# A change to a kernel

A Trainium2 kernel in Tile for eight cores. Each change is traced through the code before it is run; then its result is given, and at the end why.

## The inputs

From the reference program:

~~~python
D_MODEL = 1024
BATCH = 1
SEQ = 1024
DEPTH = 1
GRID_W = 64
CTX_LEN = 256
FOURIER_WIDTH = D_MODEL // 2
FOURIER_GROUPS = 4
FOURIER_GROUP_DIM = FOURIER_WIDTH // FOURIER_GROUPS
LRU_WIDTH = D_MODEL
LRU_HEADS = 8
LRU_HEAD_DIM = LRU_WIDTH // LRU_HEADS
LRU_CONV_W = 4
LRU_C = 8.0
N_DIR = 2
D_FF = 2816
N_MOD = 6
RMS_EPS = 1e-6
IN_WIDTH = FOURIER_WIDTH + 2 * LRU_WIDTH + 2 * D_MODEL
kernel_name = "fourier_rglru_convffn_hybrid_dit"
_drawn_inputs = setup_float32
def setup_float32(seed: int = 0) -> dict:
    key = jax.random.key(0)
    ks = jax.random.split(key, 24)
    f32 = jnp.float32
    L, D, R, F = DEPTH, D_MODEL, LRU_WIDTH, FOURIER_WIDTH
    def nrm(k, shape, scale):
        return jax.random.normal(k, shape, f32) * scale
    a_target = jax.random.uniform(ks[12], (L, N_DIR, R), f32, 0.9, 0.999)
    sig = a_target ** (1.0 / LRU_C)
    lru_lambda = jnp.log(sig) - jnp.log1p(-sig)
    return {
        "x": nrm(ks[0], (BATCH, SEQ, D), 1.0),
        "c": nrm(ks[1], (BATCH, D), 1.0),
        "ctx": nrm(ks[2], (BATCH, CTX_LEN, D), 1.0),
        "c_ctx": nrm(ks[3], (D,), 1.0),
        "mod_w": nrm(ks[4], (L, D, N_MOD * D), 0.5 * D ** -0.5),
        "mod_b": nrm(ks[5], (L, N_MOD * D), 0.02),
        "norm1_g": 1.0 + nrm(ks[6], (L, D), 0.02),
        "norm2_g": 1.0 + nrm(ks[7], (L, D), 0.02),
        "w_in": nrm(ks[8], (L, D, IN_WIDTH), D ** -0.5),
        "lru_conv_w": nrm(ks[9], (L, LRU_CONV_W, R), LRU_CONV_W ** -0.5),
        "lru_conv_b": nrm(ks[10], (L, R), 0.02),
        "lru_ga_w": nrm(ks[11], (L, N_DIR, LRU_HEADS, LRU_HEAD_DIM, LRU_HEAD_DIM), LRU_HEAD_DIM ** -0.5),
        "lru_ga_b": nrm(ks[13], (L, N_DIR, R), 0.02),
        "lru_gx_w": nrm(ks[14], (L, N_DIR, LRU_HEADS, LRU_HEAD_DIM, LRU_HEAD_DIM), LRU_HEAD_DIM ** -0.5),
        "lru_gx_b": nrm(ks[15], (L, N_DIR, R), 0.02),
        "lru_lambda": lru_lambda,
        "w_fourier": nrm(ks[16], (L, F, D), F ** -0.5),
        "w_lru_out": nrm(ks[17], (L, R, D), R ** -0.5),
        "w_o": nrm(ks[18], (L, D, D), D ** -0.5),
        "ffn_w_up": nrm(ks[19], (L, D, 2 * D_FF), D ** -0.5),
        "ffn_conv_w": nrm(ks[20], (L, 3, 3, 2 * D_FF), 1.0 / 3.0),
        "ffn_conv_b": nrm(ks[21], (L, 2 * D_FF), 0.02),
        "ffn_w_down": nrm(ks[22], (L, D_FF, D), D_FF ** -0.5),
        "final_g": 1.0 + nrm(ks[23], (D,), 0.02),
    }
def setup_float32(seed=0):
    import zlib
    import numpy as np
    out = dict(_drawn_inputs(seed))
    spreads = {}
    factors = {'ctx': 2.944,
     'norm1_g': 6.526,
     'norm2_g': 8.0,
     'lru_ga_b': 8.0,
     'lru_gx_b': 8.0,
     'ffn_conv_b': 8.0,
     'final_g': 2.915}
    for name, (base, spread) in spreads.items():
        noise = np.random.default_rng([zlib.crc32(name.encode()), seed]).standard_normal(out[name].shape)
        drawn = base * np.exp(spread * noise) if base else spread * noise
        out[name] = __import__('jax').numpy.asarray(drawn.astype(out[name].dtype))
    for name, factor in factors.items():
        out[name] = (out[name] * factor).astype(out[name].dtype)
    return out
def setup_inputs():
    return {k: jnp.asarray(v).astype(jnp.bfloat16) for k, v in setup_float32(0).items()}
~~~

## The kernel

This version passes the check below. Parts that the changes do not touch are left out, as marked.

~~~python
import numpy as np
import concourse.bass as bass
from concourse import mybir
from concourse.libnrt import (
    PhysicalAddress,
    get_dma_mask_from_physical,
    logical_to_physical_core_id,
)
bf = mybir.dt.bfloat16
f32 = mybir.dt.float32
ACT = mybir.ActivationFunctionType
ALU = mybir.AluOpType
AX = mybir.AxisListType
M3 = ("core_a", "core_b", "hbm")
G8 = [list(range(8))]
EPS = 1e-6
def input_shard_spec():
    return {
        "c": (None, M3),
        "c_ctx": (M3,),
        "ctx": (None, M3, None),
        "mod_w": (None, M3, None),
# ... lines 23 to 53 left out
def kernel(tc, ins, outs):
# ... lines 55 to 60 left out
    pid = nc.sync.partition_id()
    from contextlib import ExitStack
    es2 = ExitStack()
    with ExitStack() as es:
        P = es.enter_context(tc.sbuf_pool(name="main", bufs=1))
        PS = es.enter_context(tc.psum_pool(name="ps", bufs=8))
        SH = {"wr": "S1", "wd1": "S1", "hTa": "S2", "wd0": "S2", "wo": "S4", "wdAB": "S4",
# ... lines 68 to 72 left out
        def T(shape, dt, name):
            return P.tile(shape, dt, name=name, tag=SH.get(name, name))
        def sm(dt=f32):
            return PS.tile([128, 512] if dt == f32 else [128, 1024], dt, name="bank", tag="bank")
        def big():
            return [sm(), sm()]
        DI = mybir.DependencyInfo(mybir.DependencyClass.Sync, mybir.DependencyReason.DATA)
        V, S, PE, GP = nc.vector, nc.scalar, nc.tensor, nc.gpsimd
        A = nc.scalar
        bulk = []
        LAG = 4
        def gate(inst, on):
            tc.add_manual_dep(inst.ins, on.ins.name, DI, reason="gate")
        def ld(o, i, eng=None, after=None, lag=0):
            d = (eng or nc.sync).dma_start(out=o, in_=i)
            if after is not None:
                gate(d, after)
            if lag:
                if len(bulk) >= lag:
                    gate(d, bulk[-lag])
                bulk.append(d)
            return d
        man = es.enter_context(ExitStack())
# ... lines 96 to 103 left out
        win = T([128, 8, 5, 128], bf, "win")
        ga = T([128, 2, 128], bf, "ga")
        gx = T([128, 2, 128], bf, "gx")
# ... lines 107 to 116 left out
        ld(misc[:], misc_d[:], A)
        ld(xown[0:64, :], xin[bass.ds(pid * 64, 64), :])
        ld(xown[64:128, :], xin[bass.ds(pid * 64 + 512, 64), :])
        ld(mw1[:], ins["mod_w"][0, :, 0:2048])
        ld(ctx[:], ins["ctx"][0])
        w_in = ins["w_in"][0].rearrange("(k p) n -> p k n", p=128)
        ld(win[:, :, 0, :], w_in[:, :, bass.ds(pid * 128 + 512, 128)])
        ld(parA[0:8, :], ins["norm1_g"][:].rearrange("a (k p) -> (a k) p", p=128))
        ld(parA[8:24, :], ins["mod_b"][0:1, 0:2048].rearrange("a (k p) -> (a k) p", p=128))
        ld(parA[24:28, :], ins["lru_conv_w"][0])
        ld(parA[28:29, :], ins["lru_conv_b"][:])
        ld(parA[29:31, :], ins["lru_ga_b"][0])
        ld(parA[31:33, :], ins["lru_gx_b"][0])
        ld(parA[33:35, :], ins["lru_lambda"][0])
        ld(ga[:], ins["lru_ga_w"][0, :, 0].rearrange("d i j -> i d j"))
        ld(gx[:], ins["lru_gx_w"][0, :, 0].rearrange("d i j -> i d j"))
        ident = misc[:, 0:128]
        i64 = misc[:, 128:192]
        pay1 = T([128, 32], f32, "pay1")
        pay1a = T([128, 8, 32], f32, "pay1a")
        hTa = T([128, 2, 8, 512], bf, "hTa")
        hcA = T([128, 8, 8, 32], bf, "hcT")
        zc = T([128, 259], bf, "zc")
        zx = T([128, 1027], bf, "zx")
        EO = T([128, 2, 512], bf, "EO")
        z512 = T([128, 128], bf, "z512")
        ccA = es2.enter_context(tc.collective(replica_groups=G8, shared_outs=[pay1a[:], hTa[:], hcA[:]], sems=4))
        for t_ in (zc, zx):
            n_ = t_.shape[1]
            V.memset(t_[:, 0:2], 0.0)
            V.memset(t_[:, n_ - 1:n_], 0.0)
# ... lines 148 to 160 left out
        E1 = EPS * 1024.0
        def warm(n):
            pw = sm()
            for _ in range(n):
                PE.matmul(pw[:], lhsT=ident, rhs=xown[:, 0:512], start=True, stop=True)
# ... lines 166 to 168 left out
        inc = ccA.remote_dma_broadcast_einops(pay1a[:], pay1[:], remote_sem=ccA.sems[0], repeat="R p f -> S p R f")
        ccA.wait_inc(ccA.sems[0], inc, acquire=[pay1a[:]])
        xn = T([128, 1024], bf, "xn2")
        V.tensor_scalar(xn[:], xown[:], st[:, 1:2], 32.0, ALU.mult, ALU.mult)
        xT = [sm(bf), sm(bf)]
        xnT = T([128, 2, 512], bf, "xnT")
        for kk in range(2):
# ... lines 176 to 179 left out
            trigH = ccA.last_trigger
            ccA.wait_inc(ccA.sems[1 + kk], inc, acquire=[hTa[:, kk]])
        warm(3)
        pA = sm(bf)
# ... lines 184 to 193 left out
        for k in range(8):
            PE.transpose(cT[:, 32 * k:32 * k + 32], ctx[:, 128 * k:128 * k + 128], ident[0:32, 0:32])
        cnT = T([128, 256], bf, "cnT")
        S.activation(cnT[:], cT[:, 0:256], ACT.Copy, scale=32.0)
        inc = ccA.remote_dma_broadcast_einops(hcA[:].rearrange("p r k t -> p r (k t)"), cnT[:], remote_sem=ccA.sems[3], repeat="R p f -> S p R f")
        ccA.wait_inc(ccA.sems[3], inc, acquire=[hcA[:]])
        es2.close()
        mw2 = T([128, 4096], bf, "mw2")
        wf = T([128, 4, 1024], bf, "wf")
        wr = T([128, 8, 1024], bf, "wr")
        wo = T([128, 8, 1024], bf, "wo")
        wup = T([128, 8, 2, 352], bf, "wup")
        fgb = T([128, 1024], bf, "fgb")
        ld(win[:, :, 1, :], w_in[:, :, bass.ds(pid // 2 * 128, 128)], after=trigH, lag=LAG)
        ld(win[:, :, 2, :], w_in[:, :, bass.ds(pid * 128 + 1536, 128)], lag=LAG)
        ld(win[:, :, 4, :], w_in[:, :, bass.ds(pid * 128 + 3584, 128)], lag=LAG)
        ld(win[:, :, 3, :], w_in[:, :, bass.ds(pid * 128 + 2560, 128)], lag=LAG)
        ld(chs[:], ch_d[bass.ds(pid % 2, 1)].rearrange("o p c -> (o p) c"))
        tkv = tok_d[:].rearrange("p (j s n) -> p j s n", j=4, s=2)
        cw = ins["ffn_conv_w"][0].rearrange("a b (g n) -> (a b) g n", g=2)
        cb = ins["ffn_conv_b"][0:1, :].rearrange("a (g n) -> (a g) n", g=2)
        o1, o2, o3 = pid * 352, pid * 352 + 256, pid * 352 + 320
        small = [
            (parF[63:71, :], ins["norm2_g"][:].rearrange("a (k p) -> (a k) p", p=128)),
            (parF[71:103, :], ins["mod_b"][0:1, 2048:6144].rearrange("a (k p) -> (a k) p", p=128)),
            (parF[36:45, :].rearrange("t (g p) -> t g p", g=2), cw[:, :, bass.ds(o2, 64)]),
            (parF[58:60, :], cb[:, bass.ds(o1 + 128, 128)]),
        ]
        for i in range(2):
            small.append((parF[18 * i:18 * i + 18, :], cw[:, :, bass.ds(o1 + 128 * i, 128)].rearrange("t g p -> (t g) p")))
        for c in range(2):
            small.append((parF[45:54, :].rearrange("t (c g p) -> t c g p", c=2, g=2)[:, c], cw[:, :, bass.ds(o3, 32)]))
# ... lines 226 to 229 left out
        def pop(n):
            for _ in range(n):
                if small:
                    o_, i_ = small.pop(0)
                    ld(o_, i_)
# ... lines 235 to 243 left out
        pop(99)
        wrv = ins["w_lru_out"][0].rearrange("(k p) d -> p k d", p=128)
        wov = ins["w_o"][0].rearrange("(k p) d -> p k d", p=128)
        for k in range(8):
            ld(wr[:, k, :], wrv[:, k, :], lag=LAG)
        for k in range(8):
            ld(wo[:, k, :], wov[:, k, :], lag=LAG)
        wu = ins["ffn_w_up"][0].rearrange("(k p) n -> p k n", p=128)
        for gv in range(2):
            for k in range(0, 8, 4):
                ld(wup[:, k:k + 4, gv, :], wu[:, k:k + 4, bass.ds(pid * 352 + 2816 * gv, 352)], lag=LAG)
        ld(fgb[:], ins["final_g"][:].partition_broadcast(128), lag=LAG)
        wdv = ins["ffn_w_down"][0].rearrange("(r n) d -> n r d", n=352)
        wd0 = T([128, 8, 1024], bf, "wd0")
        for r in range(8):
            ld(wd0[:, r], wdv[0:128, r], lag=LAG)
        spt = T([128, 6], f32, "spt")
        S.activation(spt[:, 0:2], pAT[:, 33:35], ACT.Abs)
        S.activation(spt[:, 0:2], spt[:, 0:2], ACT.Exp, scale=-1.0)
        S.activation(spt[:, 0:2], spt[:, 0:2], ACT.Ln, bias=1.0)
        S.activation(nh[:, 1:2], nh[:, 0:1], ACT.Tanh)
# ... lines 265 to 279 left out
        def biases(ws):
            pb = sm()
            for w in ws:
                for k in range(8):
                    PE.matmul(pb[:, 2 * w:2 * w + 2], lhsT=win[:, k, w, :], rhs=shb[:, k, :], start=(k == 0), stop=(k == 7))
            w0, w1 = ws[0], ws[-1] + 1
            V.tensor_copy(zb[:, w0:w1].rearrange("p w q -> p (w q)"), pb[:, 2 * w0:2 * w1])
            V.tensor_scalar(zbh[:, w0:w1], zb[:, w0:w1], 0.5, None, ALU.mult)
            if w0 > 0:
                for k in range(8):
                    V.tensor_scalar(win[:, k, w0:w1, :], win[:, k, w0:w1, :], Am[:, k, 0:1], None, ALU.mult)
# ... lines 291 to 301 left out
        def proj(w, ps):
            for kk in range(2):
                for g in range(2):
                    for k in range(4 * kk, 4 * kk + 4):
                        lw = wz[:, 0, k, :] if w == 0 else win[:, k, w, :]
                        PE.matmul(ps[g][:], lhsT=lw, rhs=hTa[:, kk, 4 * g:4 * g + 4, 128 * (k % 4):128 * (k % 4) + 128],
                                  start=(k == 0), stop=(k == 7))
        def nat(ps, g):
            return ps[g][:].rearrange("p (r c f) -> p r c f", c=2, f=64)
        def natv(t, g):
            return t.rearrange("p (c r f) -> p r c f", c=2, f=64)[:, 4 * g:4 * g + 4]
# ... lines 313 to 353 left out
        U = T([128, 1024], bf, "U")
# ... lines 355 to 374 left out
        def scan(d):
            q_ = q_s[d]
            V.tensor_tensor(q_[:], q_[:], ti_[d][:], ALU.mult)
            if d == 0:
                V.tensor_tensor_scan(q_[:], tr_[d][:], q_[:], 0.0, ALU.mult, ALU.add)
            else:
                V.tensor_tensor_scan(q_[:, ::-1], tr_[d][:, ::-1], q_[:, ::-1], 0.0, ALU.mult, ALU.add)
# ... lines 382 to 393 left out
        S.copy(V2[:, :, :, 0, :], pvv)
        S.activation(V2[:, :, :, 1, :], pvv, ACT.Copy, scale=sgnf[:])
        scan(1)
        pgr = big()
        proj(4, pgr)
        py = sm()
        for j in range(4):
            for s_ in range(2):
                PE.matmul(py[:], lhsT=V2[:, 2 * j + s_].rearrange("p a c q -> p (a c q)"), rhs=toks[:, j, s_, :],
                          start=(j == 0 and s_ == 0), stop=(j == 3 and s_ == 1))
        YT = T([128, 512], bf, "YT")
        Yall = T([128, 4, 2, 64], bf, "Yall")
        Rall = T([128, 8, 128], bf, "Rall")
        tga = [T([128, 8, 128], bf, f"tga{w}") for w in (3, 4)]
        pay2 = T([128, 32], f32, "pay2")
        pay2a = T([128, 8, 32], f32, "pay2a")
        ccB = es2.enter_context(tc.collective(replica_groups=G8, shared_outs=[Yall[:], Rall[:], tga[0][:], tga[1][:], pay2a[:]], sems=5))
        nB = [0]
        def sendB(o, acq, i, kw):
            sem = ccB.sems[nB[0]]
            nB[0] += 1
            inc = ccB.remote_dma_broadcast_einops(o, i, remote_sem=sem, **kw)
            ccB.wait_inc(sem, inc, acquire=[acq])
        gy = T([128, 1024], bf, "gy")
        for g in range(2):
            gs = slice(512 * g, 512 * g + 512)
            S.activation(gy[:, gs], py2[g][:], ACT.Gelu_apprx_tanh, bias=zb[:, 2, 0:1])
        S.copy(YT[:], py[:])
        sendB(Yall[:].rearrange("p a c f -> p (a c) f"), Yall[:], YT[:], dict(rearrange="R (ac q) (S f) -> S (R q) ac f", sizes=dict(q=16, f=64)))
        pm2 = sm()
        for j in range(32):
            PE.matmul(pm2[:, j:j + 1], lhsT=mw2[:, 128 * j:128 * j + 128], rhs=sT[:, 0:1], start=True, stop=True)
        S.copy(pay2[:], pm2[:, 0:32])
        sendB(pay2a[:], pay2a[:], pay2[:], dict(repeat="R p f -> S p R f"))
        RT = T([128, 1024], bf, "RT")
        RTs = T([128, 8, 2, 64], bf, "RTs")
        V.tensor_tensor(RT[:], q_s[0][:, 256:1280], q_s[1][:, 0:1024], ALU.add)
        V.tensor_tensor(RTs[:], RT[:].rearrange("p (c r f) -> p r c f", c=2, f=64), gy[:].rearrange("p (r c f) -> p r c f", c=2, f=64), ALU.mult)
        def gatesend(w, pg):
            tg = T([128, 8, 128], bf, f"tg{w}")
            for g in range(2):
                S.activation(tg[:, 4 * g:4 * g + 4].rearrange("p r t -> p (r t)"), pg[g][:], ACT.Tanh, scale=0.5, bias=zbh[:, w, 0:1])
            sendB(tga[w - 3][:], tga[w - 3][:], tg[:], dict(rearrange="R p S f -> S p R f"))
        pF = sm(bf)
        PE.transpose(pF[:, 0:103], parF[:], ident[0:103, 0:103])
        pFT = T([128, 103], f32, "pFT")
        S.copy(pFT[:], pF[:, 0:103])
        gatesend(4, pgr)
        pgf = big()
        proj(3, pgf)
        sendB(Rall[:], Rall[:], RTs[:].rearrange("p s c f -> p s (c f)"), dict(rearrange="R p S f -> S p R f"))
        gatesend(3, pgf)
        es2.close()
        mt2 = T([128, 32], f32, "mt2")
        V.tensor_reduce(mt2[:], pay2a[:].rearrange("p r c -> p c r"), axis=AX.X, op=ALU.add)
        V.tensor_tensor(mt2[:], mt2[:], pFT[:, 71:103], ALU.add)
        A2 = T([128, 8], f32, "A2")
# ... lines 451 to 455 left out
        ups = [T([128, 2, 18, 66], bf, f"ups{i}") for i in range(2)]
        upA = T([128, 18, 66], bf, "upsA")
        upB = T([128, 10, 66], bf, "upsB")
# ... lines 459 to 463 left out
        def wsl(k, t):
            if t < 4:
                return wup[:, k, t % 2, 128 * (t // 2):128 * (t // 2) + 128]
            return wAB[:, k, 0:128] if t == 4 else wAB[:, k, 128:192]
        wAB = T([128, 8, 192], bf, "wAB")
# ... lines 469 to 472 left out
        for gv in range(3):
            cc_ = (pFT[:, gv:18:2] if gv < 2 else pFT[:, 36:45]).unsqueeze(2).broadcast_to([128, 9, 64])
            V.tensor_tensor(cvd[:, gv], i64.unsqueeze(1).broadcast_to([128, 9, 64]), cc_, ALU.mult)
        gb = T([128, 2048], bf, "gb")
        mT = T([128, 1024], bf, "mT")
        m2T = T([128, 1024], bf, "m2T")
        def gbhalf(q):
            pgb = big()
            for j in range(8):
                PE.matmul(pgb[j // 4][:, 128 * (j % 4):128 * (j % 4) + 128], lhsT=sb2[:, 8 * q + j:8 * q + j + 1].broadcast_to([128, 128]), rhs=ident, start=True, stop=True)
            return pgb
        def gbcopy(q, pgb):
            for h in range(2):
                S.copy(gb[:, 1024 * q + 512 * h:1024 * q + 512 * h + 512], pgb[h][:])
        pft = big()
        prt = big()
        for h in range(2):
            hs = slice(512 * h, 512 * h + 512)
            for D in range(4 * h, 4 * h + 4):
                for a in range(4):
                    PE.matmul(pft[h][:, 128 * (D % 4):128 * (D % 4) + 128], lhsT=wf[:, a, 128 * D:128 * D + 128], rhs=Yall[:, a].rearrange("p c f -> p (c f)"), start=(a == 0), stop=(a == 3))
            V.scalar_tensor_tensor(mT[:, hs], tga[0][:, 4 * h:4 * h + 4].rearrange("p r t -> p (r t)"), 1.0, pft[h][:], ALU.add, ALU.mult)
        for h in range(2):
            hs = slice(512 * h, 512 * h + 512)
            for D in range(4 * h, 4 * h + 4):
                for k in range(8):
                    PE.matmul(prt[h][:, 128 * (D % 4):128 * (D % 4) + 128], lhsT=wr[:, k, 128 * D:128 * D + 128], rhs=Rall[:, k], start=(k == 0), stop=(k == 7))
            V.scalar_tensor_tensor(m2T[:, hs], tga[1][:, 4 * h:4 * h + 4].rearrange("p r t -> p (r t)"), 1.0, prt[h][:], ALU.add, ALU.mult)
            V.tensor_tensor(mT[:, hs], mT[:, hs], m2T[:, hs], ALU.add)
        gbcopy(0, gbhalf(0))
        x1 = T([128, 1024], bf, "x1")
        t2 = T([128, 1024], bf, "t2")
        st2 = T([128, 8], f32, "st2")
        h2T = T([128, 2, 512], bf, "h2T")
        h2a = [T([128, 8, 4, 2, 64], bf, f"h2a{c}") for c in range(2)]
        rbc = T([128, 128], bf, "rbc")
        ra = T([128, 8, 2, 64], bf, "ra")
        ccC = es2.enter_context(tc.collective(replica_groups=G8, shared_outs=[h2a[0][:], h2a[1][:], ra[:]], sems=3))
        def wab_scale(o, n, i):
            for k in range(8):
                GP.tensor_scalar(wAB[:, k, o:o + 2 * n].rearrange("p (g n) -> p g n", g=2), wup[:, k, :, i:i + n], A2[:, k:k + 1], 1.0, ALU.mult, ALU.mult)
        wab_scale(128, 32, 320)
        po = [sm(), sm(), sm()]
        pieces = [(0, 512), (512, 256), (768, 256)]
        def womm(n_):
            o, w = pieces[n_]
            for k in range(8):
                PE.matmul(po[n_][:, 0:w], lhsT=mT[:, 128 * k:128 * k + 128], rhs=wo[:, k, o:o + w], start=(k == 0), stop=(k == 7))
        def x1ev(n_):
            o, w = pieces[n_]
            V.tensor_tensor(t2[:, o:o + w], po[n_][:, 0:w], gb[:, o:o + w], ALU.mult)
            V.tensor_tensor(x1[:, o:o + w], t2[:, o:o + w], xown[:, o:o + w], ALU.add)
        pT2 = [sm(bf), sm(bf)]
        def h2tr(kk):
            for k in range(4):
                kd = 4 * kk + k
                PE.transpose(pT2[kk][:, 128 * k:128 * k + 128], x1[:, 128 * kd:128 * kd + 128], ident)
        def h2send(kk):
            inc = ccC.remote_dma_broadcast_einops(h2a[kk][:].rearrange("p r k c f -> p r (k c f)"), h2T[:, kk], remote_sem=ccC.sems[kk], repeat="R p f -> S p R f")
            ccC.wait_inc(ccC.sems[kk], inc, acquire=[h2a[kk][:]])
        pbu = sm()
        def bumm(lst):
            for ps_, t, gv, off, n in lst:
                for k in range(8):
                    PE.matmul(pbu[ps_, t:t + 1], lhsT=wup[:, k, gv, off:off + n], rhs=sb2[:, 16 + k:17 + k], start=(k == 0), stop=(k == 7))
        womm(0)
        womm(1)
        x1ev(0)
        x1ev(1)
        h2tr(0)
        S.copy(h2T[:, 0], pT2[0][:, 0:512])
        h2send(0)
        womm(2)
        x1ev(2)
        for n_, (o, w) in enumerate(pieces):
            S.activation(junk[:, o:o + w], x1[:, o:o + w], ACT.Square, accum_out=st2[:, 4 + n_:5 + n_])
        bumm(bls[0:4])
        h2tr(1)
        V.tensor_copy(h2T[:, 1], pT2[1][:, 0:512])
        h2send(1)
        trigC = ccC.last_trigger
        V.tensor_scalar(st2[:, 0:1], st2[:, 4:5], st2[:, 5:6], None, ALU.add)
        V.tensor_scalar(st2[:, 2:3], st2[:, 0:1], st2[:, 6:7], E1, ALU.add, ALU.add)
        GP.tensor_tensor(st2[:, 3:4], st2[:, 2:3], neg5[:, 0:1], ALU.pow)
        bumm(bls[4:])
        V.tensor_copy(bu[:], pbu[:, 0:6])
        for k in range(2):
            V.tensor_scalar(wup[:, k, :, 0:256], wup[:, k, :, 0:256], A2[:, k:k + 1], None, ALU.mult)
        for k in range(2, 4):
            S.activation(wup[:, k, :, 0:256], wup[:, k, :, 0:256], ACT.Copy, scale=A2[:, k:k + 1])
        dg = T([128, 128], bf, "dg")
        V.tensor_scalar(dg[:], ident, st2[:, 3:4], 32.0, ALU.mult, ALU.mult)
        pR = sm()
        PE.matmul(pR[:, 0:128], lhsT=misc[:, 193:194].broadcast_to([128, 128]), rhs=dg[:], start=True, stop=True)
        V.tensor_copy(rbc[:], pR[:, 0:128])
        inc = ccC.remote_dma_broadcast_einops(ra[:].rearrange("p r c f -> p r (c f)"), rbc[:], remote_sem=ccC.sems[2], repeat="R p f -> S p R f")
        ccC.wait_inc(ccC.sems[2], inc, acquire=[ra[:]])
        es2.close()
        pgb1 = gbhalf(1)
        warm(6)
        for k in range(4, 6):
            V.tensor_scalar(wup[:, k, :, 0:256], wup[:, k, :, 0:256], A2[:, k:k + 1], None, ALU.mult)
        for k in range(6, 8):
            S.activation(wup[:, k, :, 0:256], wup[:, k, :, 0:256], ACT.Copy, scale=A2[:, k:k + 1])
        gbcopy(1, pgb1)
        nbu = T([128, 6], f32, "nbu")
# ... lines 579 to 587 left out
        for b in range(2):
            for c in range(2):
                d_, s_ = slice(64 * c, 64 * c + 64), slice(64 * b, 64 * b + 64)
                V.tensor_copy(bd[d_, 2 * b:2 * b + 2], bw[s_, 0:2])
                V.tensor_copy(bd[d_, 4 + b:5 + b], bw[s_, 4:5])
        cb0 = T([128, 6], f32, "cb0")
        V.tensor_tensor(cb0[:, 0:4], pFT[:, 54:58], bd[:, 0:4], ALU.add)
        V.tensor_tensor(cb0[:, 4:6], pFT[:, 60:62], bd[:, 4:6], ALU.add)
        for up, t in ((ups[1][:, 0], 2), (upB[:], 5), (ups[1][:, 1], 3), (upA[:], 4), (ups[0][:, 0], 0), (ups[0][:, 1], 1)):
            n_ = up.shape[1]
            S.activation(up[:, 0:n_:n_ - 1, :], up[:, 0:n_:n_ - 1, :], ACT.Identity, bias=nbu[:, t:t + 1])
            S.activation(up[:, 1:n_ - 1, 0:66:65], up[:, 1:n_ - 1, 0:66:65], ACT.Identity, bias=nbu[:, t:t + 1])
        wab_scale(0, 64, 256)
        wd1 = T([128, 8, 1024], bf, "wd1")
        wdAB = T([128, 6, 1024], bf, "wdAB")
        for a in range(6):
            ld(wdAB[:, a, :], wdv[256 + 16 * a:272 + 16 * a].rearrange("q r d -> r q d"), after=trigC, lag=LAG)
        for r in range(8):
            ld(wd1[:, r], wdv[128:256, r], lag=LAG)
        man.close()
        man.enter_context(tc.manual_schedule(engines={mybir.EngineType.PE}))
        Gall0 = T([128, 8, 2, 64], bf, "Gall0")
        Gall1 = T([128, 8, 2, 64], bf, "Gall1")
        GallAB = T([128, 6, 2, 64], bf, "GallAB")
        ccD = es2.enter_context(tc.collective(replica_groups=G8, shared_outs=[Gall0[:], Gall1[:], GallAB[:]], sems=7))
        nD = [0]
        def sendD(o, acq, i, kw):
            sem = ccD.sems[nD[0]]
            nD[0] += 1
            inc = ccD.remote_dma_broadcast_einops(o, i, remote_sem=sem, **kw)
            ccD.wait_inc(sem, inc, acquire=[acq])
        def upmm(ps, t, c, kks=(0, 1)):
            for kk in kks:
                for k in range(4):
                    PE.matmul(ps[c][:], lhsT=wsl(4 * kk + k, t), rhs=h2a[kk][:, :, k, c, :], start=(kk + k == 0), stop=(kk + k == 4))
        def upB_mm(kk):
            for k in range(4):
                for c in range(2):
                    PE.matmul(pUB[64 * c:64 * c + 64, :], lhsT=wsl(4 * kk + k, 5), rhs=h2a[kk][:, :, k, c, :], start=(kk + k == 0), stop=(kk + k == 4))
        def evac(up, ps, t, c):
            o = up[:, 1 + 8 * c:9 + 8 * c, 1:65]
            iv = ps[c][:].rearrange("p (y x) -> p y x", x=64)
            V.tensor_tensor(o, iv, ra[:, :, c, :], ALU.mult)
        npr = [0]
        def conv(up, acc, rows, wcol, bcol):
            def tap(t):
                return up[:, t // 3:t // 3 + rows, t % 3:t % 3 + 64]
            av = acc.rearrange("p (y x) -> p y x", x=64)
            V.tensor_scalar(av, tap(0), pFT[:, wcol(0):wcol(0) + 1], cb1[:, bcol:bcol + 1], ALU.mult, ALU.add)
            for t in range(1, 9):
                pr = T([128, 1024], bf, f"pr{npr[0] % 6}")
                npr[0] += 1
                pv_ = pr[:, 0:64 * rows].rearrange("p (y x) -> p y x", x=64)
                sc = pFT[:, wcol(t):wcol(t) + 1]
                if t in (2, 4, 6):
                    S.activation(pv_, tap(t), ACT.Copy, scale=sc)
                else:
                    GP.tensor_scalar(pv_, tap(t), sc, 1.0, ALU.mult, ALU.mult)
                V.tensor_tensor(acc, acc, pr[:, 0:64 * rows], ALU.add)
        pU1, pUB = big(), sm()
        for kk in range(2):
            for c in range(2):
                upmm(pU1, 2, c, (kk,))
                if kk:
                    evac(ups[1][:, 0], pU1, 2, c)
            upB_mm(kk)
        pBv = pUB[:].rearrange("p (y x) -> p y x", x=64)
        for c in range(2):
            cs_, os_ = slice(64 * c, 64 * c + 64), slice(64 - 64 * c, 128 - 64 * c)
            V.tensor_tensor(upB[cs_, 1:9, 1:65], pBv[cs_], ra[cs_, :, c, :], ALU.mult)
            V.tensor_tensor(upB[os_, 9 if c else 0, 1:65], pBv[cs_, 0 if c else 7, :], ra[cs_, 0 if c else 7, c, :], ALU.mult)
        accg = T([128, 1024], bf, "accg")
        conv(ups[1][:, 0], accg[:], 16, lambda t: 18 + 2 * t, 0)
        pU2 = big()
        for c in range(2):
            upmm(pU2, 3, c)
            evac(ups[1][:, 1], pU2, 3, c)
        accB = T([128, 512], bf, "accB")
        conv(upB, accB[:], 8, lambda t: 45 + t, 2)
        pUA = big()
        for c in range(2):
            upmm(pUA, 4, c)
            evac(upA[:], pUA, 4, c)
        accv = T([128, 1024], bf, "accv")
        conv(ups[1][:, 1], accv[:], 16, lambda t: 18 + 2 * t + 1, 1)
        def peconv(up, gv):
            pq = big()
            for t in range(9):
                dy, dx = t // 3, t % 3
                for r in range(2):
                    for c in range(2):
                        PE.matmul(pq[r][64 * c:64 * c + 64, :], lhsT=cvd[64 * r:64 * r + 64, gv, t, :],
                                  rhs=up[64 * r:64 * r + 64, 8 * c + dy:8 * c + dy + 8, dx:dx + 64],
                                  start=(t == 0), stop=(t == 8))
            return pq
        G = ACT.Gelu_apprx_tanh
        pU0 = big()
        for c in range(2):
            upmm(pU0, 0, c)
            evac(ups[0][:, 0], pU0, 0, c)
        pqA = peconv(upA, 2)
        pU0 = big()
        for c in range(2):
            upmm(pU0, 1, c)
            evac(ups[0][:, 1], pU0, 1, c)
        pqg = peconv(ups[0][:, 0], 0)
        pqv = peconv(ups[0][:, 1], 1)
        glA = T([128, 512], bf, "glA")
        S.activation(glA[:], pqA[0][:], G, bias=cb0[:, 4:5])
        V.scalar_tensor_tensor(glA[:], pqA[1][:], cb0[:, 5:6], glA[:], ALU.add, ALU.mult)
        glB = T([128, 512], bf, "glB")
        for c in range(2):
            vs = slice(64 * c + 32, 64 * c + 64)
            S.activation(glB[vs, :], accB[64 * c:64 * c + 32, :], G)
            V.tensor_tensor(glB[vs, :], glB[vs, :], accB[vs, :], ALU.mult)
        S.activation(accg[:], accg[:], G)
        V.tensor_tensor(accg[:], accg[:], accv[:], ALU.mult)
        gl = T([128, 2, 512], bf, "gl0")
        for r in range(2):
            S.activation(gl[:, r, :], pqg[r][:], G, bias=cb0[:, 2 * r:2 * r + 1])
            V.scalar_tensor_tensor(gl[:, r, :], pqv[r][:], cb0[:, 2 * r + 1:2 * r + 2], gl[:, r, :], ALU.add, ALU.mult)
        aq = dict(rearrange="R (a q) (S f) -> S (R q) a f", sizes=dict(q=16, f=64))
        for c in range(2):
            sendD(GallAB[:, 4:6, c, :], GallAB[:, 4:6, c, :], glB[64 * c + 32:64 * c + 64, :], aq)
        sendD(Gall1[:], Gall1[:], accg[:].rearrange("p (c s f) -> p c s f", c=2, s=8), dict(rearrange="R p c S f -> S p R c f"))
        for c in range(2):
            sendD(GallAB[:, 0:4, c, :], GallAB[:, 0:4, c, :], glA[64 * c:64 * c + 64, :], aq)
        for r in range(2):
            sendD(Gall0[64 * r:64 * r + 64].rearrange("p r c f -> p r (c f)"), Gall0[64 * r:64 * r + 64], gl[:, r, :],
                  dict(rearrange="R (c p) (S f) -> S p R (c f)", sizes=dict(c=2, f=64)))
        es2.close()
        pd = [sm(), sm(), sm()]
        lst = [(GallAB[:, a], wdAB[:, a]) for a in (4, 5)] + [(Gall1[:, r], wd1[:, r]) for r in range(8)] + [(GallAB[:, a], wdAB[:, a]) for a in range(4)] + [(Gall0[:, r], wd0[:, r]) for r in range(8)]
        seq = [(n_, h) for n_ in range(14) for h in range(3)] + [(n_, h) for h in range(3) for n_ in range(14, 22)]
        for n_, h in seq:
            g_, w_ = lst[n_]
            o, w = pieces[h]
            PE.matmul(pd[h][:, 0:w], lhsT=g_.rearrange("p c f -> p (c f)"), rhs=w_[:, o:o + w],
                      start=(n_ == 0), stop=(n_ == len(lst) - 1))
        man.close()
        for h, (o, w) in enumerate(pieces):
            hs = slice(o, o + w)
            V.tensor_tensor(t2[:, hs], pd[h][:, 0:w], gb[:, 1024 + o:1024 + o + w], ALU.mult)
            V.tensor_tensor(x1[:, hs], x1[:, hs], t2[:, hs], ALU.add)
            S.activation(junk[:, hs], x1[:, hs], ACT.Square, accum_out=st2[:, 4 + h:5 + h])
        V.tensor_scalar(st2[:, 0:1], st2[:, 4:5], st2[:, 5:6], None, ALU.add)
        V.tensor_scalar(st2[:, 2:3], st2[:, 0:1], st2[:, 6:7], E1, ALU.add, ALU.add)
# ... lines 735 to 740 left out
        ET = mybir.EngineType
        with tc.collective(replica_groups=G8, shared_outs=[f_[:] for f_ in fall], sems=4) as cc:
            for a, b in ((0, 128), (128, 640), (640, 1024)):
                V.tensor_scalar(fin[:, a:b], x1[:, a:b], st2[:, 3:4], 32.0, ALU.mult, ALU.mult)
            for arm in tc.SwitchCoreId([ET.Pool, ET.SP, ET.Activation], n=128):
# ... lines 746 to 753 left out
                else:
# ... lines 755 to 758 left out
                    for h in range(4):
                        cc.wait_inc(cc.sems[h], got, acquire=[fall[h][:]])
                        for c in range(2):
                            (nc.sync if c == 0 else nc.scalar).dma_start(out=ov[c][:, 1:8, cuts[h]:cuts[h + 1]], in_=fall[h][64 * c:64 * c + 64])
~~~

## The check

Each version is built for the chip and then run in the instruction-level simulator with its race detector on. The run must end, and the outputs must be finite and agree with the reference within bounds. A version can fail by a data race, a semaphore race, a deadlock, NaN or inf, wrong values, a read of memory that it has not written, or a refusal by the build. The simulator fills memory that was never written with NaN and refuses most reads of bytes that still belong to an earlier tile. Tile gives a tile its slot at its first write; tiles of one tag take their slots in the order in which the code first writes them, while other ready work may be reordered; a deadlock over slots is found when the kernel is built.

## Change 1, to the kernel above

~~~diff
--- before.py
+++ after.py
@@ -128,8 +128,6 @@
         ld(parA[29:31, :], ins["lru_ga_b"][0])
         ld(parA[31:33, :], ins["lru_gx_b"][0])
         ld(parA[33:35, :], ins["lru_lambda"][0])
-        ld(ga[:], ins["lru_ga_w"][0, :, 0].rearrange("d i j -> i d j"))
-        ld(gx[:], ins["lru_gx_w"][0, :, 0].rearrange("d i j -> i d j"))
         ident = misc[:, 0:128]
         i64 = misc[:, 128:192]
         pay1 = T([128, 32], f32, "pay1")
@@ -205,9 +203,11 @@
         wup = T([128, 8, 2, 352], bf, "wup")
         fgb = T([128, 1024], bf, "fgb")
         ld(win[:, :, 1, :], w_in[:, :, bass.ds(pid // 2 * 128, 128)], after=trigH, lag=LAG)
+        ld(ga[:], ins["lru_ga_w"][0, :, 0].rearrange("d i j -> i d j"))
+        ld(gx[:], ins["lru_gx_w"][0, :, 0].rearrange("d i j -> i d j"))
         ld(win[:, :, 2, :], w_in[:, :, bass.ds(pid * 128 + 1536, 128)], lag=LAG)
-        ld(win[:, :, 4, :], w_in[:, :, bass.ds(pid * 128 + 3584, 128)], lag=LAG)
-        ld(win[:, :, 3, :], w_in[:, :, bass.ds(pid * 128 + 2560, 128)], lag=LAG)
+        for k in range(0, 8, 4):
+            ld(win[:, k:k + 4, 3:5, :], w_in[:, k:k + 4, bass.ds(pid * 256 + 2560, 256)].rearrange("p k (w n) -> p k w n", w=2), lag=LAG)
         ld(chs[:], ch_d[bass.ds(pid % 2, 1)].rearrange("o p c -> (o p) c"))
         tkv = tok_d[:].rearrange("p (j s n) -> p j s n", j=4, s=2)
         cw = ins["ffn_conv_w"][0].rearrange("a b (g n) -> (a b) g n", g=2)
@@ -255,7 +255,7 @@
         ld(fgb[:], ins["final_g"][:].partition_broadcast(128), lag=LAG)
         wdv = ins["ffn_w_down"][0].rearrange("(r n) d -> n r d", n=352)
         wd0 = T([128, 8, 1024], bf, "wd0")
-        for r in range(8):
+        for r in range(3):
             ld(wd0[:, r], wdv[0:128, r], lag=LAG)
         spt = T([128, 6], f32, "spt")
         S.activation(spt[:, 0:2], pAT[:, 33:35], ACT.Abs)
@@ -404,10 +404,10 @@
         YT = T([128, 512], bf, "YT")
         Yall = T([128, 4, 2, 64], bf, "Yall")
         Rall = T([128, 8, 128], bf, "Rall")
-        tga = [T([128, 8, 128], bf, f"tga{w}") for w in (3, 4)]
+        tga = T([128, 2, 8, 128], bf, "tga")
         pay2 = T([128, 32], f32, "pay2")
         pay2a = T([128, 8, 32], f32, "pay2a")
-        ccB = es2.enter_context(tc.collective(replica_groups=G8, shared_outs=[Yall[:], Rall[:], tga[0][:], tga[1][:], pay2a[:]], sems=5))
+        ccB = es2.enter_context(tc.collective(replica_groups=G8, shared_outs=[Yall[:], Rall[:], tga[:], pay2a[:]], sems=5))
         nB = [0]
         def sendB(o, acq, i, kw):
             sem = ccB.sems[nB[0]]
@@ -433,7 +433,7 @@
             tg = T([128, 8, 128], bf, f"tg{w}")
             for g in range(2):
                 S.activation(tg[:, 4 * g:4 * g + 4].rearrange("p r t -> p (r t)"), pg[g][:], ACT.Tanh, scale=0.5, bias=zbh[:, w, 0:1])
-            sendB(tga[w - 3][:], tga[w - 3][:], tg[:], dict(rearrange="R p S f -> S p R f"))
+            sendB(tga[:, w - 3], tga[:, w - 3], tg[:], dict(rearrange="R p S f -> S p R f"))
         pF = sm(bf)
         PE.transpose(pF[:, 0:103], parF[:], ident[0:103, 0:103])
         pFT = T([128, 103], f32, "pFT")
@@ -484,6 +484,10 @@
         def gbcopy(q, pgb):
             for h in range(2):
                 S.copy(gb[:, 1024 * q + 512 * h:1024 * q + 512 * h + 512], pgb[h][:])
+        def gv_(a):
+            return a.rearrange("p (r w t) -> p r w t", r=2, w=2)
+        def gt_(i, h):
+            return tga[:, :, 4 * i + 2 * h:4 * i + 2 * h + 2, :].rearrange("p w r t -> p r w t")
         pft = big()
         prt = big()
         for h in range(2):
@@ -491,13 +495,13 @@
             for D in range(4 * h, 4 * h + 4):
                 for a in range(4):
                     PE.matmul(pft[h][:, 128 * (D % 4):128 * (D % 4) + 128], lhsT=wf[:, a, 128 * D:128 * D + 128], rhs=Yall[:, a].rearrange("p c f -> p (c f)"), start=(a == 0), stop=(a == 3))
-            V.scalar_tensor_tensor(mT[:, hs], tga[0][:, 4 * h:4 * h + 4].rearrange("p r t -> p (r t)"), 1.0, pft[h][:], ALU.add, ALU.mult)
+            V.scalar_tensor_tensor(gv_(mT[:, hs]), gt_(0, h), 1.0, gv_(pft[h][:]), ALU.add, ALU.mult)
         for h in range(2):
             hs = slice(512 * h, 512 * h + 512)
             for D in range(4 * h, 4 * h + 4):
                 for k in range(8):
                     PE.matmul(prt[h][:, 128 * (D % 4):128 * (D % 4) + 128], lhsT=wr[:, k, 128 * D:128 * D + 128], rhs=Rall[:, k], start=(k == 0), stop=(k == 7))
-            V.scalar_tensor_tensor(m2T[:, hs], tga[1][:, 4 * h:4 * h + 4].rearrange("p r t -> p (r t)"), 1.0, prt[h][:], ALU.add, ALU.mult)
+            V.scalar_tensor_tensor(gv_(m2T[:, hs]), gt_(1, h), 1.0, gv_(prt[h][:]), ALU.add, ALU.mult)
             V.tensor_tensor(mT[:, hs], mT[:, hs], m2T[:, hs], ALU.add)
         gbcopy(0, gbhalf(0))
         x1 = T([128, 1024], bf, "x1")
@@ -512,8 +516,8 @@
             for k in range(8):
                 GP.tensor_scalar(wAB[:, k, o:o + 2 * n].rearrange("p (g n) -> p g n", g=2), wup[:, k, :, i:i + n], A2[:, k:k + 1], 1.0, ALU.mult, ALU.mult)
         wab_scale(128, 32, 320)
-        po = [sm(), sm(), sm()]
-        pieces = [(0, 512), (512, 256), (768, 256)]
+        po = [sm() for _ in range(4)]
+        pieces = [(0, 256), (256, 256), (512, 256), (768, 256)]
         def womm(n_):
             o, w = pieces[n_]
             for k in range(8):
@@ -535,24 +539,22 @@
             for ps_, t, gv, off, n in lst:
                 for k in range(8):
                     PE.matmul(pbu[ps_, t:t + 1], lhsT=wup[:, k, gv, off:off + n], rhs=sb2[:, 16 + k:17 + k], start=(k == 0), stop=(k == 7))
-        womm(0)
-        womm(1)
-        x1ev(0)
-        x1ev(1)
+        for n_ in range(3):
+            womm(n_)
+            x1ev(n_)
         h2tr(0)
         S.copy(h2T[:, 0], pT2[0][:, 0:512])
         h2send(0)
-        womm(2)
-        x1ev(2)
+        womm(3)
+        x1ev(3)
         for n_, (o, w) in enumerate(pieces):
             S.activation(junk[:, o:o + w], x1[:, o:o + w], ACT.Square, accum_out=st2[:, 4 + n_:5 + n_])
         bumm(bls[0:4])
         h2tr(1)
         V.tensor_copy(h2T[:, 1], pT2[1][:, 0:512])
         h2send(1)
-        trigC = ccC.last_trigger
-        V.tensor_scalar(st2[:, 0:1], st2[:, 4:5], st2[:, 5:6], None, ALU.add)
-        V.tensor_scalar(st2[:, 2:3], st2[:, 0:1], st2[:, 6:7], E1, ALU.add, ALU.add)
+        V.tensor_scalar(st2[:, 0:1], st2[:, 4:5], st2[:, 5:6], st2[:, 6:7], ALU.add, ALU.add)
+        V.tensor_scalar(st2[:, 2:3], st2[:, 0:1], st2[:, 7:8], E1, ALU.add, ALU.add)
         GP.tensor_tensor(st2[:, 3:4], st2[:, 2:3], neg5[:, 0:1], ALU.pow)
         bumm(bls[4:])
         V.tensor_copy(bu[:], pbu[:, 0:6])
@@ -567,6 +569,7 @@
         V.tensor_copy(rbc[:], pR[:, 0:128])
         inc = ccC.remote_dma_broadcast_einops(ra[:].rearrange("p r c f -> p r (c f)"), rbc[:], remote_sem=ccC.sems[2], repeat="R p f -> S p R f")
         ccC.wait_inc(ccC.sems[2], inc, acquire=[ra[:]])
+        trigC = ccC.last_trigger
         es2.close()
         pgb1 = gbhalf(1)
         warm(6)
@@ -597,15 +600,17 @@
             n_ = up.shape[1]
             S.activation(up[:, 0:n_:n_ - 1, :], up[:, 0:n_:n_ - 1, :], ACT.Identity, bias=nbu[:, t:t + 1])
             S.activation(up[:, 1:n_ - 1, 0:66:65], up[:, 1:n_ - 1, 0:66:65], ACT.Identity, bias=nbu[:, t:t + 1])
-        wab_scale(0, 64, 256)
+            if t == 3:
+                for k in range(8):
+                    S.activation(wAB[:, k, 0:128].rearrange("p (g n) -> p g n", g=2), wup[:, k, :, 256:320], ACT.Copy, scale=A2[:, k:k + 1])
         wd1 = T([128, 8, 1024], bf, "wd1")
         wdAB = T([128, 6, 1024], bf, "wdAB")
+        for r in range(3, 8):
+            ld(wd0[:, r], wdv[0:128, r], after=trigC if r == 3 else None, lag=LAG)
         for a in range(6):
-            ld(wdAB[:, a, :], wdv[256 + 16 * a:272 + 16 * a].rearrange("q r d -> r q d"), after=trigC, lag=LAG)
+            ld(wdAB[:, a, :], wdv[256 + 16 * a:272 + 16 * a].rearrange("q r d -> r q d"), lag=LAG)
         for r in range(8):
             ld(wd1[:, r], wdv[128:256, r], lag=LAG)
-        man.close()
-        man.enter_context(tc.manual_schedule(engines={mybir.EngineType.PE}))
         Gall0 = T([128, 8, 2, 64], bf, "Gall0")
         Gall1 = T([128, 8, 2, 64], bf, "Gall1")
         GallAB = T([128, 6, 2, 64], bf, "GallAB")
@@ -634,42 +639,21 @@
                 return up[:, t // 3:t // 3 + rows, t % 3:t % 3 + 64]
             av = acc.rearrange("p (y x) -> p y x", x=64)
             V.tensor_scalar(av, tap(0), pFT[:, wcol(0):wcol(0) + 1], cb1[:, bcol:bcol + 1], ALU.mult, ALU.add)
+            yield
             for t in range(1, 9):
                 pr = T([128, 1024], bf, f"pr{npr[0] % 6}")
                 npr[0] += 1
                 pv_ = pr[:, 0:64 * rows].rearrange("p (y x) -> p y x", x=64)
                 sc = pFT[:, wcol(t):wcol(t) + 1]
-                if t in (2, 4, 6):
+                if t % 2 == 0:
                     S.activation(pv_, tap(t), ACT.Copy, scale=sc)
                 else:
                     GP.tensor_scalar(pv_, tap(t), sc, 1.0, ALU.mult, ALU.mult)
                 V.tensor_tensor(acc, acc, pr[:, 0:64 * rows], ALU.add)
-        pU1, pUB = big(), sm()
-        for kk in range(2):
-            for c in range(2):
-                upmm(pU1, 2, c, (kk,))
-                if kk:
-                    evac(ups[1][:, 0], pU1, 2, c)
-            upB_mm(kk)
-        pBv = pUB[:].rearrange("p (y x) -> p y x", x=64)
-        for c in range(2):
-            cs_, os_ = slice(64 * c, 64 * c + 64), slice(64 - 64 * c, 128 - 64 * c)
-            V.tensor_tensor(upB[cs_, 1:9, 1:65], pBv[cs_], ra[cs_, :, c, :], ALU.mult)
-            V.tensor_tensor(upB[os_, 9 if c else 0, 1:65], pBv[cs_, 0 if c else 7, :], ra[cs_, 0 if c else 7, c, :], ALU.mult)
-        accg = T([128, 1024], bf, "accg")
-        conv(ups[1][:, 0], accg[:], 16, lambda t: 18 + 2 * t, 0)
-        pU2 = big()
-        for c in range(2):
-            upmm(pU2, 3, c)
-            evac(ups[1][:, 1], pU2, 3, c)
-        accB = T([128, 512], bf, "accB")
-        conv(upB, accB[:], 8, lambda t: 45 + t, 2)
-        pUA = big()
-        for c in range(2):
-            upmm(pUA, 4, c)
-            evac(upA[:], pUA, 4, c)
-        accv = T([128, 1024], bf, "accv")
-        conv(ups[1][:, 1], accv[:], 16, lambda t: 18 + 2 * t + 1, 1)
+                yield
+        def run(g, n):
+            for _ in range(n):
+                next(g)
         def peconv(up, gv):
             pq = big()
             for t in range(9):
@@ -681,28 +665,68 @@
                                   start=(t == 0), stop=(t == 8))
             return pq
         G = ACT.Gelu_apprx_tanh
-        pU0 = big()
+        accg = T([128, 1024], bf, "accg")
+        accv = T([128, 1024], bf, "accv")
+        accB = T([128, 512], bf, "accB")
+        glA = T([128, 512], bf, "glA")
+        glB = T([128, 512], bf, "glB")
+        gl = T([128, 2, 512], bf, "gl0")
+        pU1, pUB = big(), sm()
+        for kk in range(2):
+            for c in range(2):
+                upmm(pU1, 2, c, (kk,))
+                if kk:
+                    evac(ups[1][:, 0], pU1, 2, c)
+            upB_mm(kk)
+        cg = conv(ups[1][:, 0], accg[:], 16, lambda t: 18 + 2 * t, 0)
+        cB = conv(upB, accB[:], 8, lambda t: 45 + t, 2)
+        cv = conv(ups[1][:, 1], accv[:], 16, lambda t: 18 + 2 * t + 1, 1)
+        run(cg, 2)
+        pBv = pUB[:].rearrange("p (y x) -> p y x", x=64)
         for c in range(2):
-            upmm(pU0, 0, c)
-            evac(ups[0][:, 0], pU0, 0, c)
+            cs_, os_ = slice(64 * c, 64 * c + 64), slice(64 - 64 * c, 128 - 64 * c)
+            V.tensor_tensor(upB[cs_, 1:9, 1:65], pBv[cs_], ra[cs_, :, c, :], ALU.mult)
+            V.tensor_tensor(upB[os_, 9 if c else 0, 1:65], pBv[cs_, 0 if c else 7, :], ra[cs_, 0 if c else 7, c, :], ALU.mult)
+        run(cg, 1)
+        pU2 = big()
+        upmm(pU2, 3, 0)
+        evac(ups[1][:, 1], pU2, 3, 0)
+        run(cg, 3)
+        upmm(pU2, 3, 1)
+        evac(ups[1][:, 1], pU2, 3, 1)
+        run(cg, 3)
+        pUA = big()
+        upmm(pUA, 4, 0)
+        evac(upA[:], pUA, 4, 0)
+        run(cB, 5)
+        upmm(pUA, 4, 1)
+        evac(upA[:], pUA, 4, 1)
+        run(cB, 4)
+        pUg = big()
+        upmm(pUg, 0, 0)
+        evac(ups[0][:, 0], pUg, 0, 0)
+        S.activation(accg[:], accg[:], G)
+        run(cv, 3)
+        upmm(pUg, 0, 1)
+        evac(ups[0][:, 0], pUg, 0, 1)
+        run(cv, 3)
+        vss = [slice(64 * c + 32, 64 * c + 64) for c in range(2)]
+        for c in range(2):
+            S.activation(glB[vss[c], :], accB[64 * c:64 * c + 32, :], G)
+        pUv = big()
+        upmm(pUv, 1, 0)
+        evac(ups[0][:, 1], pUv, 1, 0)
+        run(cv, 3)
+        for c in range(2):
+            V.tensor_tensor(glB[vss[c], :], glB[vss[c], :], accB[vss[c], :], ALU.mult)
+        V.tensor_tensor(accg[:], accg[:], accv[:], ALU.mult)
+        upmm(pUv, 1, 1)
+        evac(ups[0][:, 1], pUv, 1, 1)
         pqA = peconv(upA, 2)
-        pU0 = big()
-        for c in range(2):
-            upmm(pU0, 1, c)
-            evac(ups[0][:, 1], pU0, 1, c)
         pqg = peconv(ups[0][:, 0], 0)
         pqv = peconv(ups[0][:, 1], 1)
-        glA = T([128, 512], bf, "glA")
         S.activation(glA[:], pqA[0][:], G, bias=cb0[:, 4:5])
         V.scalar_tensor_tensor(glA[:], pqA[1][:], cb0[:, 5:6], glA[:], ALU.add, ALU.mult)
-        glB = T([128, 512], bf, "glB")
-        for c in range(2):
-            vs = slice(64 * c + 32, 64 * c + 64)
-            S.activation(glB[vs, :], accB[64 * c:64 * c + 32, :], G)
-            V.tensor_tensor(glB[vs, :], glB[vs, :], accB[vs, :], ALU.mult)
-        S.activation(accg[:], accg[:], G)
-        V.tensor_tensor(accg[:], accg[:], accv[:], ALU.mult)
-        gl = T([128, 2, 512], bf, "gl0")
         for r in range(2):
             S.activation(gl[:, r, :], pqg[r][:], G, bias=cb0[:, 2 * r:2 * r + 1])
             V.scalar_tensor_tensor(gl[:, r, :], pqv[r][:], cb0[:, 2 * r + 1:2 * r + 2], gl[:, r, :], ALU.add, ALU.mult)
@@ -717,6 +741,7 @@
                   dict(rearrange="R (c p) (S f) -> S p R (c f)", sizes=dict(c=2, f=64)))
         es2.close()
         pd = [sm(), sm(), sm()]
+        pieces = [(0, 512), (512, 256), (768, 256)]
         lst = [(GallAB[:, a], wdAB[:, a]) for a in (4, 5)] + [(Gall1[:, r], wd1[:, r]) for r in range(8)] + [(GallAB[:, a], wdAB[:, a]) for a in range(4)] + [(Gall0[:, r], wd0[:, r]) for r in range(8)]
         seq = [(n_, h) for n_ in range(14) for h in range(3)] + [(n_, h) for h in range(3) for n_ in range(14, 22)]
         for n_, h in seq:
~~~

### Trace

1. Hunks, in order.
 - `ga`/`gx` loads move from before `ccA` to after the `win` slot-1 load.
 - `win` slots 3 and 4 come from columns `pid*256+2560`, 256 wide, in two k-halves.
 - `wd0` loads only r=0..2 early.
 - `tga` becomes one `[128, 2, 8, 128]` tile; `gatesend` targets `tga[:, w-3]`.
 - `gv_`/`gt_` reindex both gate multiplies.
 - `po` has four banks, `pieces` four entries; x1 order and the `st2` sums follow.
 - `trigC` is taken after the `ra` send.
 - `wAB[:, :, 0:128]` is scaled on ScalarE inside the edge loop; `wd0` r=3..7 load late; the `man` close and reopen goes.
 - `conv` becomes a generator, t=8 goes to ScalarE, and the up projection is interleaved.
 - `pieces` is reset to three entries before the `pd` loop.

2. `ga`/`gx`: who writes them before the first read? The new loads follow `ld(win[:, :, 1, :], ..., after=trigH, lag=LAG)`. Printed lines before that point only allocate `ga` and `gx`. The reads are in left-out lines; a head gate needs the conv result, which needs projection 0 from `hTa`, and `proj` is defined only further down. Lines 148 to 160 and 184 to 193 are partly unseen and are not guessed at. Tile orders a later read behind the DMA. The suspicion rests on no printed line.

3. The `win` source range. `IN_WIDTH` = 512+2048+2048 = 4608. For pid 7: 7*256+2560 = 4352, plus 256 = 4608, exactly the end. The destination is `[128, 4, 2, 128]` for k=0..3 and 4..7, and the source rearranged with `w=2` has the same shape. Slots 3 and 4 are written for all eight k. `biases` and `proj` index `win[:, k, w]`, so the biases `zb`/`zbh` for w=3 and w=4 follow the columns held. No index escapes.

4. Does the gate mapping survive? Core R, slot w' = w-3 now holds columns 2560 + 256R + 128w', which is block 2R+w' of sixteen. Blocks 0..7 are the first gate, 8..15 the second. The receivers have `tga[:, w', R, :]`.
 - `gt_(i, h)` takes R = 4i+2h+r and permutes to r, w', t. Its block is 2(4i+2h+r)+w' = 8i+4h+2r+w'.
 - `gv_` splits 512 columns as (r, w, t) with t=128, so position (r, w') is D = 4h+2r+w'.
 - i=0,h=0: R 0,1, blocks 0..3, D 0..3. i=0,h=1: R 2,3, blocks 4..7. i=1,h=1: R 6,7, blocks 12..15, the second gate's 4..7.
 Block and D agree in each case, and both gates receive the same tanh with scale 0.5, so a core holding two blocks of one gate needs no different function.

5. Is the new operand legal? The in0 pattern has three free dims with steps 128, 1024, 1 and the partition in dim 0, as the Trainium skill's SBUF page requires of an operand. The PSUM input is a contiguous bank, one PSUM tensor input only, and the output is SBUF. The existing `V.tensor_tensor(RTs[:], ...)` also has three free dims after the permutation. The element counts are 2*2*128 = 512 on all three operands.

6. `ccB` semaphores: the sends are Yall, pay2a, gate 4, Rall, gate 3, so `nB` reaches 5 with `sems=5`. Each send has its own semaphore. Could acquiring only half of `tga` leave the other half unordered? Both halves are acquired separately, w'=1 and w'=0, and `gt_` reads both, so V depends on both waits. The destination halves do not overlap: 2 KiB each per partition.

7. The tile `tga` has 2*8*128*2 = 4096 bytes, the sum of the former two. Whether `SH` names `tga3` or `tga4` is in left-out lines; the space total cannot be formed.

8. Four `po` banks. First-write order: `pft` 2, `prt` 2, `pgb` 2, then po0, po1, po2, pT2[0], po3, pbu, pT2[1], pR. Is there a cycle over eight slots? po2 is the ninth bank and needs `pft`'s release, whose readers are the `mT` operations, all earlier in code. pT2[0] likewise. po3 and pbu take `prt` releases, pT2[1] and pR take `pgb` releases after `gbcopy(0, ...)`. Each holder's last reader precedes the new first write. At the peak po, pT2, pbu and pR are eight. `pgb1` then needs po0/po1, whose readers `x1ev(0)`, `x1ev(1)` are long before.

9. Pieces and sums. `h2tr(0)` reads x1 columns 0..511, pieces 0 and 1, evacuated in the first loop; `h2tr(1)` reads 512..1023, pieces 2 and 3. Squares go to `st2` columns 4..7 of `[128, 8]`. The new sum is (4+5+6), then +7 + E1: all four. The two pointer scalars are both fp32, so they have the same dtype, as the Trainium skill's VectorE page demands. The tail uses the three-piece list, reset before `pd`, and sums columns 4..6; the stale column 7 is not read by the printed tail.

10. `trigC = ccC.last_trigger` now sits after the third broadcast and before its only use in `after=trigC if r == 3 else None`. It is a code-earlier instruction, so the gate is not cyclic. The lag gate of r=3 is `bulk[-4]` = the `fgb` load; r=4 gates on `wd0` r=0. The wdAB loads no longer carry `after=trigC`; could they or the wd1 loads overwrite `wo` or `wr`? They share S4 and S1, and their slots come free only after `womm(3)` and the `prt` matmuls have released them. All eight `wd0` rows are written, 0..2 and 3..7, before `pd` reads them.

11. `wAB`: at t==3 the ScalarE copies read `wup[:, k, :, 256:320]` and write columns 0..127, once, as t=3 occurs once among 2,5,3,4,0,1. The in-place scalings touch only 0:256, so no double scale. Columns 128..191 still come from `wab_scale(128, 32, 320)`. `wsl(k, 4)` reads after both.

12. Generator counts: nine yields each, the last after t=8. cg: 2+1+3+3 = 9. cB: 5+4 = 9. cv: 3+3+3 = 9. No call meets StopIteration and no tap is missed.

13. Inputs at each start. `run(cg, 2)` follows both evacuations of `ups[1][:, 0]` in the kk=1 trip. `run(cB, 5)` follows the `pBv` loop writing `upB`; creating cB earlier executes nothing. `run(cv, 3)` follows both `evac(ups[1][:, 1], pU2, 3, ·)`. Gelu on `accg` follows cg's ninth step; `glB` follows cB's ninth; `accg*accv` follows cv's ninth. `peconv` for upA, ups[0][:, 0], ups[0][:, 1] each follow both halves' evacuations.

14. The rotating `pr` tiles: 24 in all over six names, in generator order, which is sequential cg, cB, cv. Tile pr0 of step 7 waits for the add of step 1, code-earlier. t=8 now goes to ScalarE, still written before its add.

15. Banks in this section: pU1 2, pUB 1, pU2 2, pUA 2, pUg 2, pUv 2, then pqA, pqg, pqv 6, then pd 3. Every evacuation stands before the banks of the peconvs are needed; with pqA, pqg, pqv live, two remain, and pd[2] takes a released pqA bank after the glA operations. No cycle appears.

16. The removed `man.close()` keeps the earlier manual schedule (engines unseen) until after `pd`. Could code order then hang? In steps 12 to 15 each reader, send and slot release stands code-later than what it needs, so code order is a valid order on every engine. `ccD` still makes 2+1+2+2 = 7 sends on 7 semaphores.

17. First-write order: `glB` now precedes `glA` and the last `pr` tiles. If an unseen `SH` entry made `glB` share a tag with one of the last `pr` tiles, a slot cycle would follow; no printed line says so.

18. Weighing: no printed line gives a fault. The riskiest new access is the V read of `tga` through `gt_`, closed by 8i+4h+2r+w' matching D in step 4 and by the two waits. Residual risk lies in the unseen tag map and the longer manual schedule. The forecast is a pass.

Verdict before the run: it passes the check (chance of passing: 84 in 100).

### Result

The version was refused by the build.

~~~text
AssertionError: scalar_tensor_tensor: in0 lowers to [[2048, 128], [128, 2], [1024, 2], [1, 128]], which has 3 free dimensions of more than one element; the compiler back end takes at most two besides the partition dimension (contiguous dimensions merge: slice or rearrange the operand so that they do, or issue one scalar_tensor_tensor per outer index) (the compiler back end: "ScalarTensorTensor instruction requires 2D or 3D inputs")
~~~

## Trying a fix

The message refuses in0 of a scalar_tensor_tensor. [2048, 128] is the partition dimension of tga, with rows of 2*8*128 elements. The free dimensions come from gt_: [128, 2] is r, a step between cores; [1024, 2] is w, a step between gate slots; [1, 128] is t. The order r, w, t has steps 128, 1024, 1, so nothing merges, and three exceed the two allowed. Trace step 5 counted these three and took them as legal. The changed line reading gt_(0, h) sets it off; the one reading gt_(1, h) has the same slip. The repair must keep the mapping with two free dimensions. One instruction per r leaves [1024, 2], [1, 128] in in0, while gv_ gives 256 contiguous elements; the tile layout and the sends stay untouched.

~~~diff
--- before.py
+++ after.py
@@ -496,5 +496,6 @@
                 for a in range(4):
                     PE.matmul(pft[h][:, 128 * (D % 4):128 * (D % 4) + 128], lhsT=wf[:, a, 128 * D:128 * D + 128], rhs=Yall[:, a].rearrange("p c f -> p (c f)"), start=(a == 0), stop=(a == 3))
-            V.scalar_tensor_tensor(gv_(mT[:, hs]), gt_(0, h), 1.0, gv_(pft[h][:]), ALU.add, ALU.mult)
+            for r in range(2):
+                V.scalar_tensor_tensor(gv_(mT[:, hs])[:, r], gt_(0, h)[:, r], 1.0, gv_(pft[h][:])[:, r], ALU.add, ALU.mult)
         for h in range(2):
             hs = slice(512 * h, 512 * h + 512)
@@ -502,5 +503,6 @@
                 for k in range(8):
                     PE.matmul(prt[h][:, 128 * (D % 4):128 * (D % 4) + 128], lhsT=wr[:, k, 128 * D:128 * D + 128], rhs=Rall[:, k], start=(k == 0), stop=(k == 7))
-            V.scalar_tensor_tensor(gv_(m2T[:, hs]), gt_(1, h), 1.0, gv_(prt[h][:]), ALU.add, ALU.mult)
+            for r in range(2):
+                V.scalar_tensor_tensor(gv_(m2T[:, hs])[:, r], gt_(1, h)[:, r], 1.0, gv_(prt[h][:])[:, r], ALU.add, ALU.mult)
             V.tensor_tensor(mT[:, hs], mT[:, hs], m2T[:, hs], ALU.add)
         gbcopy(0, gbhalf(0))
~~~

Each instruction covers 2*128 elements with at most two free dimensions, and r = 0, 1 cover all 512 columns of a half once. Block 8i+4h+2r+w still meets D = 4h+2r+w. No tile, bank or semaphore is added. The refusal came before slots and space were settled, so the unseen tag map, the tga tile of 4096 bytes and the longer manual schedule could still hide a second fault. A pass is likelier than not. Chance of passing: 82 in 100.

The patched version passed the check.

The run confirms that both gate multiplies build and give right values when issued per `r`; the patched version was not run on a chip. The patch cures the fault for the check: in0 itself changes, and the block mapping stays. It needs one instruction more for each half of each gate, four more in all. Storing `tga` with the core outside the slot is another place to mend. The other hunks passed together, none tested alone.

## Why change 1 failed

The deciding rule comes from the message: `scalar_tensor_tensor` takes at most two free dimensions of more than one element besides the partition dimension, counted after contiguous ones merge. Before the change two separate tiles protected these lines: each gate read neighbouring cores of one tile, and `"p r t -> p (r t)"` left one free dimension.

On a chip. The build refuses this version, so no program exists and nothing reaches a chip.

The trace in hindsight. Step 5 failed. It wrote down the shape that was refused and then leaned on "The existing `V.tensor_tensor(RTs[:], ...)` also has three free dims after the permutation". That assumes `tensor_tensor` and `scalar_tensor_tensor` share one limit; the message names the latter's own. The SBUF page cited there describes a 4-D operand layout and settles the partition dimension, not this instruction's limit. The printed kernel gave a hint, since the removed lines passed one merged free dimension to the same instruction. The number two itself stands in no printed line of the kernel.

Step 4's block arithmetic is right, and the patched version keeps it, but it proves values, not legality. Step 18 named the right access as riskiest and closed it by that arithmetic and the waits, so its "no printed line gives a fault" is false, and so was the forecast of a pass. Step 15's bank order was not reached in the refused version; the patched version leaves those lines as they are, and its pass agrees with "No cycle appears".

To carry over. When a change permutes an operand of `scalar_tensor_tensor`, write out its steps and counts, merge what is contiguous, and require at most two free dimensions of more than one element; a `tensor_tensor` nearby with three free dimensions does not vouch for it.
